# A change to a kernel

A Trainium2 kernel in raw Bass. Each change is traced through the code before it is run; then its result is given, and at the end why.

## The inputs

From the reference program:

~~~python
D_MODEL = 1024
BATCH = 1
SEQ = 512
DEPTH = 1
HEAD_DIM = 128
MIX_WIDTH = D_MODEL
GDN_WIDTH = MIX_WIDTH // 2
RET_WIDTH = MIX_WIDTH - GDN_WIDTH
GDN_HEADS = GDN_WIDTH // HEAD_DIM
RET_HEADS = RET_WIDTH // HEAD_DIM
SHORT_CONV = 4
FFN_CONV = 3
D_FF = ((8 * D_MODEL // 3 + 255) // 256) * 256
CHUNK = 64
RET_ROPE_BASE = 10000.0
EPS = 1e-6
IN_SPLITS = (GDN_WIDTH, GDN_WIDTH, GDN_WIDTH, GDN_WIDTH, GDN_HEADS, GDN_HEADS,
             RET_WIDTH, RET_WIDTH, RET_WIDTH, RET_WIDTH)
IN_COLS = 4 * GDN_WIDTH + 2 * GDN_HEADS + 4 * RET_WIDTH
DEPTH_2 = 2
HEAD_DIM_2 = 64
Q_HEADS = 8
KV_HEADS = 2
GROUP = Q_HEADS // KV_HEADS
ATTN_WIDTH = Q_HEADS * HEAD_DIM_2
KV_WIDTH = KV_HEADS * HEAD_DIM_2
WINDOW = 128
BLOCK = 128
POOL_WIDTH = D_MODEL - ATTN_WIDTH
POOL_WINDOWS = (2, 4, 8, 16)
POOL_GROUPS = len(POOL_WINDOWS)
POOL_GC = POOL_WIDTH // POOL_GROUPS
EVEN_IN = ATTN_WIDTH + 2 * KV_WIDTH + ATTN_WIDTH + POOL_WIDTH + POOL_WIDTH
CONV_WIDTH = D_MODEL
CONV_K = 31
def setup_inputs(seed=0):
    out = dict(first_inputs(seed))
    for name, value in second_inputs(seed + 1).items():
        if name != "x":
            out[name + "_2"] = value
    return out
def setup_inputs(seed=0):
    import zlib
    import numpy as np
    out = dict(_drawn_inputs(seed))
    spreads = {}
    factors = {'gdn_norm_w': 4.504, 'mlp_norm_w': 2.939, 'a_sinks_2': 3.802, 'c_ln_b_2': 4.766}
    for name, (base, spread) in spreads.items():
        noise = np.random.default_rng([zlib.crc32(name.encode()), seed]).standard_normal(out[name].shape)
        drawn = base * np.exp(spread * noise) if base else spread * noise
        out[name] = __import__('jax').numpy.asarray(drawn.astype(out[name].dtype))
    for name, factor in factors.items():
        out[name] = (out[name] * factor).astype(out[name].dtype)
    return out
~~~

## The kernel

This version passes the check below. Parts that the changes do not touch are left out, as marked.

~~~python
import math
from contextlib import ExitStack
import numpy as np
import concourse.bass as bass
from concourse import mybir
P = 128
S = 512
D = 1024
KT = D // P
NB = S // P
H = 4
GW = H * P
# ... lines 13 to 31 left out
MUL, ADD, SUB = ALU.mult, ALU.add, ALU.subtract
# ... lines 33 to 66 left out
SILU_AT = {3: [0], 4: [1], 5: [2], 6: [3], 7: [4], 8: [5], 9: [6], 10: [7], 11: [8, 9], 12: [10, 11]}
T_AT = min(LEVEL_AT)
QUADS = (U1, U2, U6, U7)
WIDE = (12, U8, U8 + 4)
def unit_half(n):
    for q in QUADS:
        if 0 <= n - 2 * q < 8:
            return q + (n - 2 * q) % 4, (n - 2 * q) // 4
    return n // 2, n % 2
def halves_when_done(u):
    for q in QUADS:
        if 0 <= u - q < 4:
            return 2 * q + 5 + u - q
    for q in WIDE:
        if 0 <= u - q < 4:
            return 2 * q + 8
    return 2 * u + 2
def wide(u):
    return any(0 <= u - q < 4 for q in WIDE)
def split_when_free(p):
    if p == U5 // 2:
        return 2 * U5 - 7
    return 4 * p - 2 if 2 * (p - 2) in QUADS else 4 * (p - 1)
def m7(n):
    return M7 + n + (1 if n > SHIFT_AFTER else 0)
def squares_before(st):
    return 8 * (st if st < 3 else st - 1)
def group(p):
    return p if 2 * p < U5 else p - U5 // 2 + U4 // 2 + DOWN_GROUPS
def slot(p):
    return group(p) % 2
def loads_of_group(r):
    n = 0
    for q in range(r % 2, r + 1, 2):
        n += 0 if q < 2 else 1 if q == 2 else 3 if group(U6 // 2) <= q < group(U7 // 2) else 2
    return n
def loads_before(p):
    return loads_of_group(group(p))
def down_half(n):
    if not 2 * U4 <= n < 2 * U5:
        return None
    j, r = divmod(n - 2 * U4, DOWN_HALVES)
    if j == 0:
        return 0, FIRST_PAIR[r][0], r
    return j, min(r // 4, 2), r % 4 if r < 8 else r - 8
def build(nc, a, const, out):
    ctx = ExitStack()
    with ctx:
        base = (nc.sbuf_base + 31) // 32 * 32
        def at(name, shape, dt, off):
            return nc.alloc_sbuf_tensor_at(name, shape, dt, offset=base + off)
        def sem(name):
            return ctx.enter_context(nc.semaphore(name))
        RAW = at("raw", [P, 2, KT, 256], F32, 0)
        WH = at("w_hi", [P, 4, 4, P], F32R, 16384)
        WL = at("w_lo", [P, 4, 4, P], F32R, 24576)
        XA = at("x_a", [P, KT, 2, S], F32R, 32768)
        AR = 65536
        G = 204800
        IDENT = at("ident", [P, P], F32, G)
        ONESR = at("ones", [P, P], F32R, G + 512)
        ONES = ONESR[:, :].bitcast(F32)
        RSTD = at("rstd", [P, S], F32, G + 1024)
        ACC = at("acc", [P, S], F32, G + 3072)
        PAR = at("params", [P, NPAR], F32, G + 5120)
        VEC = PAR[:, 0:NVEC]
        GCW = PAR[:, 88:136].rearrange("p (i t) -> p i t", i=4)
        MCW = PAR[:, 136:268].rearrange("p (i t) -> p i t", i=3)
        DCW = PAR[:, 272:520].rearrange("p (i t) -> p i t", i=CK)
        RCOL = at("rstd_col", [P, NB], F32, G + 7200)
        CB = at("const_bias", [P, 4], F32, G + 7232)
        KQ = at("kq", [P, H, 2, S], F32, AR)
        V = at("v", [P, H, S], F32, AR + 16384)
        RV = at("ret_v", [P, H, NB, P], F32, AR + 24576)
        XT = at("x_t", [P, KT, S], F32, AR + 16384)
        GT = at("gates", [P, 8, S], F32, AR + 32768)
        M = at("m", [P, NB * H, P], F32, AR + 32768)
        T = at("t", [P, NB * H, P], F32, AR + 40960)
        GUH = at("decay_steps_hi", [P, NB * H, P], F32R, AR + 40960)
        GUL = at("decay_steps_lo", [P, NB * H, P], F32R, AR + 32768)
# ... lines 147 to 153 stand in the diff
        LB = at("lb", [P, NB * H, P], F32, AR + 73728)
        RR = at("rr", [P, H, S], F32, AR + 73728)
        VB = at("vb", [P, H, P], F32, AR + 81920)
        KD = at("kd", [P, H, P], F32, AR + 86016)
        UU = at("uu", [P, H, P], F32, AR + 90112)
        QD = at("qd", [P, H, P], F32, AR + 92160)
        ST8 = at("state", [P, H, P], F32, AR + 94208)
        CS = at("cos_sin", [P, 2, S], F32, AR + 96256)
        DR = at("ret_decay", [P, H, S], F32, AR + 100352)
        RQ = at("rq", [P, 2, S], F32, AR + 108544)
        RK = at("rk", [P, 2, S], F32, AR + 112640)
        RS = at("ret_s", [P, NB, P], F32, AR + 116736)
        RKT = at("ret_k_by_token", [P, 3, P], F32, AR + 118784)
        RST = at("ret_state", [P, 3, P], F32, AR + 120320)
        RQX = at("ret_q_decayed", [P, 2, 3, P], F32, AR + 121856)
        SC = at("scratch", [P, 4, S], F32, AR + 124960)
        MASK = at("masks", [P, 3 * P + 6 * 64], F32, AR + 133152)
        AB = at("ab", [16, S], F32, AR + 136224)
        ABR = at("ab_raw", [P, KT, 8], F32, AR + 138272)
        SM = at("small", [P, 12, 16], F32, G + 7264)
        ABW = at("ab_hi_lo", [P, KT, 16], F32R, AR + 116736)
        ABT = SM[:, 0:2, :].rearrange("p a b -> p (a b)").rearrange("p (c e) -> p c e", e=8)
        UPPER = MASK[:, 0:P]
        LOWER = MASK[:, P:2 * P]
        BLOCK = MASK[:, 2 * P:3 * P]
        EYEB = MASK[:, 3 * P:3 * P + BK]
        BLOCK32 = MASK[:, 3 * P + BK:3 * P + BK + 32]
        DQ = at("blocks_cut", [P, NB * H, 32], F32, AR + 73728)
        DH = at("blocks_half", [P, NB * H, 16], F32, AR + 73728 + 2048)
        DB = at("blocks", [P, NB * H, BK], F32, AR + 73728 + 3072)
        XD = at("blocks_inv", [P, NB * H, BK], F32, AR + 73728 + 4096)
        XS = at("row_spread", [P, NB * H, BK], F32, AR + 73728 + 5120)
        XP = at("row_product", [P, NB * H, BK], F32, AR + 73728 + 6144)
        GG = SM[:, 2, :]
        SMR = at("small_r", [P, 12, 16], F32R, G + 7264)
        GGH = SMR[:, 5, :]
        GGL = SMR[:, 4, :]
        BETA = SM[:, 3, :]
        RKN = SM[:, 0, :]
        VBETA = SM[:, 1, :]
        KBETA = SM[:, 9, :]
        KSSQ = SM[:, 10, :]
        GC = SM[:, 4, :]
        EGC = SM[:, 5, :]
        BEN = SM[:, 6, :]
        KDC = SM[:, 7, :]
        SPR = SM[:, 8, :]
        SPM = SM[:, 9, :]
        SPB = SM[:, 10, :]
        ALD = SM[:, 11, 0:8]
        RES = at("res", [P, KT, S], F32, AR)
        XB = at("x_b", [P, KT, 2, S], F32R, AR + 16384)
        ACTS = at("mlp_act", [P, FT, 2, S], F32R, AR + 49152)
        XT2 = at("x_t2", [P, KT, S], F32, AR + 96256)
        SQ2 = at("sq2", [P, 2, S], F32, AR + 69632)
        XS2 = at("x_sums2", [P, 4, 2, 256], F32R, 32768 + 24576)
        XS3 = at("x_sums3", [P, 4, 2, 256], F32R, AR + 28672)
        XS4 = at("x_sums4", [P, 4, 2, 256], F32R, AR + 36864)
        XSUM = (ACTS[:, 0:4, :, 256:512], XS2[:, :, :, :], XS3[:, :, :, :], XS4[:, :, :, :])
        WSUM = at("w_sums", [P, 2, 4, P], F32, AR + 45056)
        XF = at("x_sums_f", [P, 5, 4, 256], F32, 32768)
        YSUM = at("y_sums", [P, 2, 256], F32, AR + 26624)
        CF = at("conv_f", [P, 4, S], F32, 32768 + 8256)
        PRODF = at("prod_f", [P, 2, S], F32, 32768 + 16448)
        SQ4B = at("sq4b", [P, 2, S], F32, AR + 16384)
        SQW = at("sq_weighted", [P, 2, S], F32, AR + 20480)
        ACCW = at("acc_weighted", [P, S], F32, AR + 24576)
        RFIN = at("rstd_final", [P, S], F32, AR + 26624)
        A3 = AR + 49152
        QS = at("q_s", [P, 4, S], F32, A3)
        KS = at("k_s", [P, S], F32, A3 + 8192)
        VS = at("v_s", [P, NB, P], F32, A3 + 10240)
        GA = at("ga", [P, 4, S], F32, A3 + 12288)
        GB = at("gb", [P, 4, S], F32, A3 + 20480)
        PL = at("pooled", [P, 4, S], F32, A3 + 28672)
        ALI = at("alibi", [P, QH, 256], F32, A3 + 36864)
        SB = at("scores", [P, 2, 4, 256], F32, A3 + 45056)
        PTS = at("probs_t", [P, 4, 2, P], F32, A3 + 53248)
        MIXF = at("mix_f", [P, 8, S], F32, A3 + 57344)
        PW = at("pool_w", [P, 4, P], F32, A3 + 73728)
        UPD = at("u_pad", [P, 3, S + 16], F32, A3 + 75776)
        ITAB = at("inv_cnt", [P, 4, 16], F32, A3 + 82112)
        AS = at("att_small", [P, 8, 8], F32, A3 + 82368)
# ... lines 237 to 256 left out
        PS = ctx.enter_context(nc.psum_tensor("ps", [P, 8, S], F32))
        MX = PS[:, 4:8, :]
# ... lines 259 to 292 left out
        g_copied, kssq_ready, rk_ready = sem("k_gram_copied"), sem("k_ssq_ready"), sem("k_1_over_norm")
        gu_ready, osq_added = sem("gu_ready"), sem("o_and_q_squares_added")
        gc_filled, gc_ready, lb_ready = sem("gc_filled"), sem("gc_ready"), sem("lb_ready")
        gcb_filled, eb_ready, x1_ready = sem("gcb_filled"), sem("eb_ready"), sem("x1_ready")
# ... lines 297 to 521 left out
        def _(gp):
            def split_lo(n, later=0):
                gp.wait_ge(w_hi, later + n + 1)
                nc.gpsimd.tensor_tensor(ring_half(WL, n), raw_half(n), f32(ring_half(WH, n)), SUB) \
# ... lines 526 to 530 left out
            nc.gpsimd.memset(CB[:, 0:1], EPS).then_inc(ones_ready, 1)
            nc.gpsimd.memset(CB[:, 1:2], EPS * EPS * P).then_inc(ones_ready, 1)
            nc.gpsimd.memset(CB[:, 2:3], 1.0).then_inc(ones_ready, 1)
            for k in range(KT):
# ... lines 535 to 538 left out
                ins = nc.gpsimd.tensor_tensor(first_ring(WL, k), first_raw(k), f32(first_ring(WH, k)), SUB)
# ... lines 540 to 570 left out
            def tap_parts_made():
# ... lines 572 to 582 left out
                nc.gpsimd.tensor_tensor(DCWL[:, 1:32, :], DCW[:, :, :], f32(DCWH[:, 1:32, :]), SUB) \
# ... lines 584 to 620 left out
        def _(act):
# ... lines 622 to 626 left out
            def step(ins):
                steps[0] += 1
                ins.then_inc(achain, 1)
                act.wait_ge(achain, steps[0])
# ... lines 631 to 660 left out
            def operand_hi(src, dst, scale):
                nc.scalar.activation(dst, src, ACT.Copy, scale=scale).then_inc(op_hi, 1)
# ... lines 663 to 669 left out
            def rstd(st, out=RSTD[:, :], summed=PS[:, 7, :]):
                act.wait_ge(stat_filled, st + 1)
                step(nc.scalar.activation(RSTD[:, :], summed, ACT.Ln, bias=CB[:, 0:1], scale=1.0 / D))
                nc.scalar.activation(out, RSTD[:, :], ACT.Exp, scale=-0.5).then_inc(rstd_ready, 1)
# ... lines 674 to 704 left out
                d = KQ[:, u % 4, u // 4, :] if u < 8 else V[:, u - 8, :]
                nc.scalar.activation(d, d, ACT.Silu).then_inc(silu_done, 1)
            def values(c):
                act.wait_ge(tok_filled, 2 * c + 2)
                for h in range(H):
                    nc.scalar.activation(VB[:, h, :], PS[:, 5, h * P:(h + 1) * P], ACT.Copy,
                                         scale=VBETA[:, 4 * c + h:4 * c + h + 1]).then_inc(tokv_ready, 1)
            def new_values(c):
                act.wait_ge(u_filled, c + 1)
                nc.scalar.activation(UU[:, :, :], PS[:, 7, :].rearrange("p (h v) -> p h v", h=H), ACT.Copy) \
                    .then_inc(u_ready, 1)
            def outputs(c):
                act.wait_ge(so_filled, 2 * c + 1)
                nc.scalar.activation(KQ[:, :, 1, c * P:(c + 1) * P],
                                     PS[:, 6, :].rearrange("p (h i) -> p h i", h=H), ACT.Copy) \
                    .then_inc(o_ready, 1)
            def output_squares(c, n):
                act.wait_ge(op_src, 4)
                act.wait_ge(o_ready, c + n)
                nc.scalar.activation(RR[:, :, c * P:(c + n) * P], KQ[:, :, 1, c * P:(c + n) * P], ACT.Square) \
                    .then_inc(rsq_ready, 1)
            def ret_out(h):
                act.wait_ge(dr_in, 16)
                act.wait_ge(rk_filled, RK_FILLED0 + 2 * h + 1)
                nc.scalar.activation(RKT[:, :, :].rearrange("p j d -> p (j d)"), PS[:, 4, 0:3 * P], ACT.Copy,
                                     scale=DR[:, h, 2 * P:2 * P + 1]).then_inc(rk_copied, 1)
                act.wait_ge(rk_filled, RK_FILLED0 + 2 * h + 2)
                nc.scalar.activation(RST[:, 0, :], PS[:, 7, 0:P], ACT.Copy).then_inc(rk_copied, 1)
                act.wait_ge(ro_filled, h + 1)
                nc.scalar.activation(RV[:, h, :, :].rearrange("p b i -> p (b i)"), PS[:, 6, :], ACT.Copy) \
                    .then_inc(ro_ready, 1)
            def ret_values():
                act.wait_ge(rcol_ready, 1)
                act.wait_ge(bank_free, 12)
                for b in range(NB):
                    if b < NB - 1:
                        act.wait_ge(rv_done, b + 1)
                    else:
                        act.wait_ge(half_done, halves_when_done(15))
                    nc.scalar.activation(RV[:, :, b, :], PS[:, b, :].rearrange("p (h d) -> p h d", h=H),
                                         ACT.Copy, scale=RCOL[:, b:b + 1]).then_inc(bank_free, 1)
            def copy_blocks():
                act.wait_ge(c2_in, 64)
                act.wait_ge(m_ready, 1)
                for r in range(0, P, 32):
                    nc.scalar.activation(DQ[r:r + 32, :, :], M[r:r + 32, :, r:r + 32], ACT.Copy) \
                        .then_inc(blocks_cut, 1)
                nc.scalar.activation(XD[:, :, :], EYEB.unsqueeze(1).broadcast_to([P, 16, BK]), ACT.Copy) \
                    .then_inc(blocks_cut, 1)
            def ret_norm(r):
                table(LN_EXP_SET)
                act.wait_ge(rssq_filled, r + 1)
                rr = RR[:, 2 * r:2 * r + 2, :]
                step(nc.scalar.activation(rr, MX[:, 0:2, :], ACT.Ln, bias=CB[:, 0:1], scale=1.0 / P))
                nc.scalar.activation(rr, rr, ACT.Exp, scale=-0.5).then_inc(rr_ready, 1)
            def ret_operand(h):
                act.wait_ge(op_src, h + 1)
                operand_hi(RV[:, h, :, :].rearrange("p b i -> p (b i)"), XA[:, h, 0, :], 1.0)
            for u in range(U1, U2):
                if u != 14:
                    if u == 15:
                        ret_values()
                    else:
                        split_first(u)
                    if u == 16:
                        copy_blocks()
                    if u == 26:
                        new_values(0)
                    split_second(u)
                for i in SILU_AT.get(u, ()):
                    tile_silu(i)
                if u == 12:
                    act.wait_ge(silu_done, 8)
                    table(LN_EXP_SET)
                    act.wait_ge(sp_in, 1)
                    step(nc.scalar.activation(SPM, SPM, ACT.Exp))
                    step(nc.scalar.activation(SPM, SPM, ACT.Ln, bias=CB[:, 2:3]))
                    step(nc.scalar.activation(ALD[:, 0:4], ALD[:, 0:4], ACT.Exp))
                    nc.scalar.activation(SPB, SPB, ACT.Exp, scale=-1.0).then_inc(sp_done, 1)
                    act.wait_ge(g_filled, 1)
# ... lines 785 to 798 stand in the diff
                    act.wait_ge(dmm_ready, 1)
                    nc.scalar.activation(T[:, :, :], T[:, :, :], ACT.Exp).then_inc(dexp, 1)
                    act.wait_ge(dmm_ready, 2)
                    nc.scalar.activation(M[:, :, :], M[:, :, :], ACT.Exp, scale=-1.0).then_inc(dexp, 1)
                if u in RET_GAP:
                    ret_out(RET_GAP.index(u))
                if u == 24:
                    values(0)
                if u == 25:
                    act.wait_ge(ro_ready, 4)
                    nc.scalar.activation(RR[:, :, :], RV[:, :, :, :].rearrange("p h b i -> p h (b i)"),
                                         ACT.Square).then_inc(rsq_ready, 1)
                    ret_norm(0)
                    act.wait_ge(ro_filled, 4)
                    act.wait_ge(qk_filled, 1)
                    nc.scalar.activation(QSQ[:, :, :], KQ[:, :, 1, :], ACT.Square, scale=P * EPS ** 0.5) \
                        .then_inc(rsq_ready, 1)
                if u == 26:
                    values(1)
                    outputs(0)
                if u == 27:
                    ret_norm(1)
                if u == 28:
                    new_values(1)
                    values(2)
                    outputs(1)
                if u == 29:
                    act.wait_ge(bank_free, M1 + 28)
                    nc.scalar.activation(GT[:, 0:4, :], GT[:, 0:4, :], ACT.Silu).then_inc(gate_done, 1)
                if u == 30:
                    new_values(2)
                    values(3)
                    outputs(2)
                if u == 31:
                    output_squares(0, 3)
                    act.wait_ge(half_done, 2 * U2 - 1)
                    ret_operand(0)
                    ret_operand(1)
                    new_values(3)
                    ret_operand(2)
                    ret_operand(3)
                    outputs(3)
                    output_squares(3, 1)
                    act.wait_ge(bank_free, M1 + 32)
                    nc.scalar.activation(GT[:, 4:8, :], GT[:, 4:8, :], ACT.Silu).then_inc(gate_done, 1)
            table(LN_EXP_SET)
            split_hi(2 * U2 + 2)
            split_hi(2 * U2 + 3)
            def head_rstd(h):
                act.wait_ge(rssq_filled, 2 + h + 1)
                step(nc.scalar.activation(RR[:, h, :], MX[:, h, :], ACT.Ln, bias=CB[:, 1:2], scale=1.0 / P))
                nc.scalar.activation(RR[:, h, :], RR[:, h, :], ACT.Exp, scale=-0.5).then_inc(rr_ready, 1)
            def head_operand(h):
                act.wait_ge(op_src, 4 + h + 1)
                operand_hi(KQ[:, h, 1, :], XA[:, 4 + h, 0, :], 1.0)
            head_rstd(0)
            head_rstd(1)
            split_hi(2 * U2 + 4)
            head_operand(0)
            split_hi(2 * U2 + 5)
            head_rstd(2)
            head_operand(1)
            head_rstd(3)
            split_hi(2 * U2 + 6)
            head_operand(2)
            split_hi(2 * U2 + 7)
            head_operand(3)
            def from_residual(k):
                act.wait_ge(bank_free, M2 + k + 1)
                operand_hi(RES[:, k, :], XB[:, k, 0, :], vec("mlp_norm_w", k))
                square(1, k, RES[:, k, :], SQ2[:, k % 2, :])
            for u in range(U2, U3):
                k = u - U2
                splits(u)
                if k >= 1:
                    from_residual(k - 1)
            from_residual(KT - 1)
            split_hi(2 * U3 + 3)
            stat(1)
            table(SILU_SET)
# ... lines 879 to 900 left out
            def from_down(k):
# ... lines 902 to 906 left out
                nc.scalar.activation(SQW[:, k % 2, :], RES[:, k, :], ACT.Square, scale=vec("final_norm_w", k)) \
# ... lines 908 to 929 left out
            def final_rstd():
                table(LN_EXP_SET)
                act.wait_ge(stat_filled, 3)
                step(nc.scalar.activation(RFIN[:, :], PS[:, 7, :], ACT.Ln, bias=CB[:, 0:1], scale=1.0 / D))
                nc.scalar.activation(RFIN[:, :], RFIN[:, :], ACT.Exp, scale=-0.5).then_inc(rstd_ready, 1)
            def pre0_deviation():
                act.wait_ge(pre0_mean, 1)
                step(nc.scalar.activation(RSTD[:, :], ACCW[:, :], ACT.Ln, bias=CB[:, 0:1]))
                nc.scalar.activation(RSTD[:, :], RSTD[:, :], ACT.Exp, scale=-0.5).then_inc(pre0_rstd, 1)
            def probs(j):
                act.wait_ge(sc_ready, j + 1)
                lo = P if j < 2 else 0
                for t in range(4):
                    nc.scalar.activation(SB[:, j % 2, t, lo:256], SB[:, j % 2, t, lo:256], ACT.Exp,
                                         bias=AS[:, 1, t:t + 1], accum_out=AS[:, 2, t:t + 1]) \
                        .then_inc(p_exp, 1)
                nc.scalar.activation(AS[:, 3, 0:4], AS[:, 3, 0:4], ACT.Exp).then_inc(p_exp, 1)
            for u in range(U5, U6):
# ... lines 948 to 976 left out
                if j == 9:
# ... lines 978 to 980 left out
                    for g in range(4):
                        nc.scalar.activation(PL[:, g, :], MX[:, g, :], ACT.Copy,
                                             scale=vec("pool_scale", g)).then_inc(py_taken, 1)
# ... lines 984 to 1065 left out
            def ln_tile(k):
                act.wait_ge(ln_in, k + 1)
                nc.scalar.activation(CV[:, k, :], CV[:, k, :], ACT.Silu, bias=vec("ln_b", k),
                                     scale=vec("ln_g", k)).then_inc(ln_done, 1)
# ... lines 1070 to 1072 left out
            for n in range(24):
# ... lines 1074 to 1078 left out
                if n >= 4:
                    if n - 1 < 16 and n % 2 == 0:
                        gated(n // 2 - 1)
                    if n == SUMS_AFTER + 1:
                        act.wait_ge(lnsum_filled, 1)
                        nc.scalar.activation(ACC[:, :], OFFSUM, ACT.Square, scale=1.0 / D).then_inc(mean_squared, 1)
                    if n - 1 >= 16:
                        gate_silu(n - 1)
                if n == SUMS_AFTER + 1:
                    table(LN_EXP_SET)
                    act.wait_ge(var_ready, 1)
                    step(nc.scalar.activation(LOGVAR, ACC[:, :], ACT.Ln, bias=CB[:, 0:1]))
                    nc.scalar.activation(RLN, LOGVAR, ACT.Exp, scale=-0.5).then_inc(rstd_ready, 1)
# ... lines 1092 to 1132 left out
            def deviation(b):
                act.wait_ge(yss_ready, 1)
                act.wait_ge(ysq_done, NB + b + 1)
                nc.scalar.activation(AS[:, 2, b:b + 1], AS[:, 0, 4 + b:5 + b], ACT.Sqrt, bias=AS[:, 1, b:b + 1],
                                     scale=1.0 / D).then_inc(ysd_ready, 1)
# ... lines 1138 to 1154 left out
        def _(dve):
# ... lines 1156 to 1158 left out
            def step(ins):
                steps[0] += 1
                ins.then_inc(dchain, 1)
                dve.wait_ge(dchain, steps[0] if late[0] is None else late[0] + steps[0])
            def tile_done(u):
                dve.wait_ge(half_done, halves_when_done(u))
            def operand_lo(f, src, dst_lo, dst_hi, scale=1.0):
                dve.wait_ge(op_hi, f + 1)
                v.scalar_tensor_tensor(out=dst_lo, in0=src, scalar=scale, in1=f32(dst_hi), op0=MUL, op1=SUB) \
# ... lines 1168 to 1176 left out
            MX16 = MX.rearrange("p b (h i) -> p (b h) i", h=H)
            def lastdim(ap):
                return ap.unsqueeze(2).broadcast_to([P, 16, P])
# ... lines 1180 to 1219 left out
            def level(l):
# ... lines 1221 to 1235 left out
                for c in range(NB):
                    dve.wait_ge(txp_filled, n + c + 1)
                    u_ = half(TT[0:i1, 4 * c:4 * c + 4, :], 1)
                    v.tensor_tensor(u_, u_, part(4 + c, 256), SUB).then_inc(upd_done, 1)
            def level_by_halves(l):
# ... lines 1241 to 1247 left out
                for c in range(NB):
                    dve.wait_ge(txp_filled, n + c + 1)
                    for r in (slice(0, 64), slice(64, P)):
                        u_ = TT[r, 4 * c:4 * c + 4, r].rearrange("p h (b two s) -> p h b two s", two=2, s=s) \
                            [:, :, :, 1, :]
                        ins = v.tensor_tensor(u_, u_, PS[r, 4 + c, 256:256 + P]
                                              .rearrange("p (h b s) -> p h b s", h=H, s=s), SUB)
                    ins.then_inc(upd_done, 1)
            def inverse_transposed():
                dve.wait_ge(t2_ready, 1)
                for c in range(NB):
                    v.transpose(TT[:, 4 * c:4 * c + 4, :], T[:, 4 * c:4 * c + 4, :]).then_inc(tt_ready, 1)
            def level_blocks(l):
                dve.wait_ge(upd_done, 4 * (l - FIRST_LEVEL))
                if l == 3:
                    for c in range(NB):
                        v.transpose(T[:, 4 * c:4 * c + 4, :], TT[:, 4 * c:4 * c + 4, :]).then_inc(t_taken, 1)
                if l == 4:
                    for r in (slice(0, 32), slice(64, 96)):
                        v.transpose(T[r, :, r], TT[r, :, r]).then_inc(t_taken, 1)
                if l == 5:
                    lo, hi = slice(0, 32), slice(32, 64)
                    v.transpose(T[hi, :, lo], TT[lo, :, hi]).then_inc(t_taken, 1)
                    v.transpose(T[hi, :, hi], TT[hi, :, hi]).then_inc(t_taken, 1)
            def by_block(ap):
                return ap.rearrange("p (b c) -> p b c", c=BK).unsqueeze(1).broadcast_to([P, 16, P // BK, BK])
            def cut_blocks():
# ... lines 1275 to 1279 left out
                step(v.tensor_tensor(XD[:, :, 0:1], XD[:, :, 0:1], DB[:, :, 0:1], SUB))
            def eliminate(k):
# ... lines 1282 to 1287 left out
                step(v.tensor_tensor(XD[:, :, 0:w], XD[:, :, 0:w], XP[:, :, 0:w], SUB))
            def ret_scores(h):
                if h == 0:
                    dve.wait_ge(dr_in, 16)
                dve.wait_ge(rs_filled, 4 * h + 4)
                for c in (0, 2):
                    v.tensor_tensor(RS[:, c:c + 2, :], PS[:, 5, c * P:(c + 2) * P].rearrange("p (c i) -> p c i", c=2),
                                    DR[:, h, 0:P].unsqueeze(1).broadcast_to([P, 2, P]), MUL).then_inc(rs_ready, 2)
                dve.wait_ge(rk_filled, RK_FILLED0 + 2 * h + 2)
                dve.wait_ge(rk_copied, RK_COPIED0 + 2 * h + 2)
                for c in (1, 2):
                    if c == 2:
                        dve.wait_ge(rs_ready, 6 * h + 5)
                    v.scalar_tensor_tensor(out=RST[:, c, :], in0=RST[:, c - 1, :],
                                           scalar=float((1.0 - 2.0 ** (-5 - h)) ** P),
                                           in1=PS[:, 7, c * P:(c + 1) * P], op0=MUL, op1=ADD).then_inc(rs_ready, 1)
            def keys(c):
                kt = PS[:, 4, :].rearrange("p (h d) -> p h d", h=H)
                dve.wait_ge(tok_filled, 2 * c + 1)
                if c > 0:
                    state(c - 1)
                v.tensor_tensor(KD[:, :, :], kt, KDC[:, 4 * c:4 * c + 4].unsqueeze(2)
                                .broadcast_to([P, H, P]), MUL).then_inc(tokk_ready, 1)
                if c > 0:
                    v.tensor_tensor(QD[:, :, :], KQ[:, :, 1, c * P:(c + 1) * P],
                                    EB[:, 4 * c:4 * c + 4, :], MUL).then_inc(qd_ready, 1)
            def state(c):
                dve.wait_ge(so_filled, 2 * c + 2)
                for h in range(H):
                    ps = PS[:, 7, h * P:(h + 1) * P]
                    if c == 0:
                        ins = v.tensor_copy(ST8[:, h, :], ps)
                    else:
                        ins = v.scalar_tensor_tensor(out=ST8[:, h, :], in0=ST8[:, h, :],
                                                     scalar=EB[:, 4 * c + h, P - 1:P], in1=ps,
                                                     op0=MUL, op1=ADD)
                ins.then_inc(s_ready, 1)
            def corrected(c):
                dve.wait_ge(tokv_ready, 4 * (c + 1))
                dve.wait_ge(ks_filled, c)
                for h in range(H):
                    ins = v.scalar_tensor_tensor(out=VB[:, h, :], in0=PS[:, 6, h * P:(h + 1) * P],
                                                 scalar=BEN[:, 4 * c + h:4 * c + h + 1], in1=VB[:, h, :],
                                                 op0=MUL, op1=ADD)
                ins.then_inc(vb_corrected, 1)
            def add_output_squares(c, n):
                dve.wait_ge(rsq_ready, 3 if c == 0 else 4)
                q = QSQ[:, :, c * P:(c + n) * P]
                v.tensor_tensor(q, q, RR[:, :, c * P:(c + n) * P], ADD).then_inc(osq_added, 1)
            for u in range(U1, U2):
                if u == 4:
                    dve.wait_ge(ab_filled, 1)
                    v.tensor_tensor(AB[:, :], PS[0:16, 7, :], RSTD[0:16, :], MUL).then_inc(ab_rows, 1)
                if u == 8:
                    dve.wait_ge(abt_filled, 1)
                    dve.wait_ge(c2_in, 64)
                    abt = PS[:, 7, 0:64].rearrange("p (c two e) -> p c two e", two=2, e=8)
                    step(v.tensor_copy(ABT, abt[:, :, 0, :]))
                    step(v.tensor_tensor(ABT, ABT, abt[:, :, 1, :], ADD))
                    v.tensor_copy(RCOL[:, :], PS[:, 6, 0:NB]).then_inc(rcol_ready, 1)
                    spm, spr, spb = (x.rearrange("p (c h) -> p c h", h=H) for x in (SPM, SPR, SPB))
                    step(v.tensor_tensor(spr, ABT[:, :, 0:4],
                                         ALD[:, 4:8].unsqueeze(1).broadcast_to([P, NB, H]), ADD))
                    step(v.scalar_tensor_tensor(out=SPM, in0=SPR, scalar=-1.0, in1=SPR, op0=MUL, op1=ALU.min))
                    step(v.tensor_scalar(SPR, SPR, 0.0, None, ALU.max))
                    v.tensor_copy(spb, ABT[:, :, 4:8]).then_inc(sp_in, 1)
                if u == 12:
                    dve.wait_ge(sp_done, 1)
                    gg = GG.rearrange("p (c h) -> p c h", h=H)
                    spr = SPR.rearrange("p (c h) -> p c h", h=H)
                    step(v.tensor_tensor(SPR, SPR, SPM, ADD))
                    step(v.scalar_tensor_tensor(out=gg, in0=spr, scalar=-1.0,
                                                in1=ALD[:, 0:4].unsqueeze(1).broadcast_to([P, NB, H]),
                                                op0=MUL, op1=MUL))
                    step(v.tensor_scalar(SPB, SPB, 1.0, None, ADD))
                    step(v.reciprocal(BETA, SPB))
                    step(v.tensor_copy(GGH, GG))
                    step(v.tensor_tensor(GGL, GG, f32(GGH), SUB))
                    v.tensor_tensor(GUH[:, :, :], UPPER.unsqueeze(1).broadcast_to([P, 16, P]), lastdim(f32(GGH)),
                                    MUL).then_inc(gu_ready, 1)
                    v.tensor_tensor(GUL[:, :, :], UPPER.unsqueeze(1).broadcast_to([P, 16, P]), lastdim(f32(GGL)),
                                    MUL).then_inc(gu_ready, 1)
# ... lines 1370 to 1389 stand in the diff
                if u == 14:
                    dve.wait_ge(dexp, 1)
                    v.tensor_tensor(T[:, :, :], T[:, :, :], UPPER.unsqueeze(1).broadcast_to([P, 16, P]), MUL) \
                        .then_inc(dt_ready, 1)
                    dve.wait_ge(lb_ready, 1)
                    dve.wait_ge(dexp, 2)
                    step(v.tensor_tensor(M[:, :, :], M[:, :, :], LB[:, :, :], MUL))
                    v.tensor_tensor(M[:, :, :], GRAM[:, :, :], M[:, :, :], MUL).then_inc(m_ready, 1)
                if u == 16:
                    dve.wait_ge(m_ready, 1)
                    dve.wait_ge(dt_ready, 1)
                    v.tensor_copy(KDC.unsqueeze(2), T[:, :, P - 1:P])
                    dve.wait_ge(qk_filled, 1)
                    v.tensor_tensor(QKT[:, :, :], MX16, T[:, :, :], MUL).then_inc(qkt_ready, 1)
                    cut_blocks()
                    tile_done(16)
                    rotate_first(16)
                    for k in range(1, BK - 1):
                        eliminate(k)
                    dve.wait_ge(qkt_ready, 1)
                    v.tensor_tensor(T[:, :, :].rearrange("p a (b c) -> p a b c", c=BK),
                                    XD[:, :, :].unsqueeze(2).broadcast_to([P, 16, P // BK, BK]),
                                    by_block(BLOCK), MUL).then_inc(t2_ready, 1)
                if u in LEVEL_AT:
                    level(LEVEL_AT[u])
                if u in RET_GAP:
                    ret_scores(RET_GAP.index(u))
                if u + 1 in LEVEL_AT and u in LEVEL_AT:
                    level_blocks(LEVEL_AT[u + 1])
                if u in (24, 26, 28, 30):
                    keys((u - 24) // 2)
                if u == 31:
                    corrected(3)
                    add_output_squares(0, 3)
                    for h in range(H):
                        operand_lo(8 + h, RV[:, h, :, :].rearrange("p b i -> p (b i)"), XA[:, h, 1, :],
                                   XA[:, h, 0, :])
                if not 12 <= u < 16 and not 17 <= u < 24:
                    tile_done(u)
                if u == 0:
                    dve.wait_ge(rstd_ready, 1)
                if u < 12:
                    conv_tile(u)
                elif u < 16:
                    pass
                elif u < 24:
                    if u == 19:
                        inverse_transposed()
                    for n in ROTATED_AT.get(u, ()):
                        tile_done(n)
                        if n > 16 and (n, u) != (21, 23):
                            rotate_first(n)
                        if (n, u) != (21, 22):
                            rotate_second(n)
                else:
                    v.tensor_tensor(GT[:, u - 24, :], PS[:, u % 4, :], RSTD[:, :], MUL).then_inc(bank_free, 1)
                if u == 1:
                    dve.wait_ge(ab_in, 16)
                    v.tensor_copy(ABW[:, :, 0:8], ABR[:, :, :]).then_inc(ab_split, 1)
                    dve.wait_ge(ab_split, 1)
                    v.tensor_tensor(ABW[:, :, 8:16], ABR[:, :, :], f32(ABW[:, :, 0:8]), SUB).then_inc(ab_split, 1)
                if u in (27, 29):
                    corrected((u - 25) // 2)
                if u == 29:
                    dve.wait_ge(rr_ready, 2)
                    for h in range(H):
                        o = RV[:, h, :, :].rearrange("p b i -> p (b i)")
                        step(v.tensor_tensor(o, o, RR[:, h, :], MUL))
                        if h == 0:
                            dve.wait_ge(gate_done, 1)
                        v.tensor_tensor(o, o, GT[:, h, :], MUL).then_inc(op_src, 1)
            add_output_squares(3, 1)
            dve.wait_ge(gate_done, 2)
            for h in range(H):
                o = KQ[:, h, 1, :]
                v.scalar_tensor_tensor(out=o, in0=o, scalar=vec("gdn_norm_w"), in1=GT[:, 4 + h, :],
                                       op0=MUL, op1=MUL).then_inc(head_gated, 1)
            for h in range(H + 1):
                if h < H:
                    dve.wait_ge(rr_ready, 2 + h + 1)
# ... lines 1470 to 1490 left out
            with dve.Fori(0, 11) as i:
# ... lines 1492 to 1511 left out
                for j in range(2):
# ... lines 1513 to 1515 left out
                    v.tensor_tensor(act_lo, PRODF[:, j, :], f32(act_hi), SUB).then_inc(ff_lo, 1)
# ... lines 1517 to 1522 left out
            def x_sum_lo(i):
                dve.wait_ge(xsum_hi, i + 1)
                v.tensor_tensor(XSUM[i][:, :, 1, :], XF[:, (1, 4, 2, 0)[i], :, :], f32(XSUM[i][:, :, 0, :]), SUB) \
                    .then_inc(xsum_lo, 1)
            def w_sums(j):
# ... lines 1528 to 1533 left out
                v.tensor_tensor(WSUM[:, 1, :, :], WSUM[:, 0, :, :], w11, SUB).then_inc(wsum_ready, 1)
                v.tensor_tensor(w21, w11, w21, SUB).then_inc(wsum_ready, 1)
            def last_w_sum(j):
# ... lines 1537 to 1539 left out
                v.tensor_tensor(WSUM[:, 0, :, :], RAW[:, g % 2, 4:8, 0:P], WSUM[:, 1, :, :], SUB) \
# ... lines 1541 to 1562 left out
            step(v.tensor_tensor(XF[:, 2, :, :], XF[:, 3, :, :], XF[:, 1, :, :], SUB))
            v.tensor_tensor(XF[:, 1, :, :], XF[:, 1, :, :], XF[:, 0, :, :], SUB).then_inc(xsum_f, 1)
            dve.wait_ge(xsum_f, 1)
            v.tensor_tensor(XF[:, 4, :, :], XF[:, 3, :, :], XF[:, 1, :, :], SUB).then_inc(xsum_f, 1)
# ... lines 1567 to 1570 left out
            v.tensor_tensor(XF[:, 0, :, :], XF[:, 0, :, :], XF[:, 4, :, :], SUB).then_inc(xsum_f, 1)
# ... lines 1572 to 1598 left out
            def scores(j):
# ... lines 1600 to 1609 left out
                step(v.tensor_tensor(AS[:, 3, 0:4], sink, AS[:, 0, 0:4], SUB))
# ... lines 1611 to 1619 left out
            def pool(g):
# ... lines 1621 to 1626 left out
                step(v.scalar_tensor_tensor(out=PL[:, g, :], in0=src[:, 16:], scalar=0.5 ** (g + 1),
                                            in1=UPD[:, 0, 16:], op0=MUL, op1=SUB))
                step(v.tensor_tensor(src[:, 16:32], src[:, 16:32], ITAB[:, g, :], MUL))
                v.tensor_tensor(PL[:, g, 0:16], src[:, 16:32], UPD[:, 0, 16:32], SUB).then_inc(pool_ready, 1)
# ... lines 1631 to 1706 left out
            def glu(k):
# ... lines 1708 to 1719 left out
                v.tensor_tensor(GL[:, k % 2, HEAD:], GLU[:, k % 2, :], f32(GH[:, k % 2, HEAD:]), SUB) \
# ... lines 1721 to 1737 left out
            def center(k):
                dve.wait_ge(dchain, steps[0])
                dve.wait_ge(cv_ready, k + 1)
                v.scalar_tensor_tensor(out=CV[:, k, :], in0=CV[:, k, :], scalar=vec("dw_b", k), in1=MEAN,
                                       op0=ADD, op1=SUB).then_inc(centered, 1)
# ... lines 1743 to 1754 left out
            def ln_statistics():
                dve.wait_ge(lnsum_filled, 2)
                dve.wait_ge(mean_squared, 1)
                step(v.scalar_tensor_tensor(out=ACC[:, :], in0=PS[:, 6, :], scalar=1.0 / D, in1=ACC[:, :],
                                            op0=MUL, op1=SUB))
# ... lines 1760 to 1852 left out
        def _(pe):
# ... lines 1854 to 2102 left out
            def level(l):
# ... lines 2104 to 2108 left out
                for c in range(NB):
# ... lines 2110 to 2118 left out
                    for h in range(H):
                        a_ = 4 * c + h
                        if l == 5:
                            ins = mm(PS[0:64, 4 + c, h * 64:(h + 1) * 64], M[64:P, a_, 0:64],
                                     half(TT[64:P, a_, :], 1), start=True, stop=True)
                        else:
                            for r in halves:
                                ins = mm(PS[r, 4 + c, h * 32:(h + 1) * 32], M[r, a_, r],
                                         half(TT[r, a_, r], 1), start=True, stop=True)
# ... lines 2128 to 2156 left out
            def new_values(c):
# ... lines 2158 to 2161 left out
                for h in range(H):
                    ins = mm(PS[:, 7, h * P:(h + 1) * P], TT[:, 4 * c + h, :], VB[:, h, :], start=True, stop=True)
# ... lines 2164 to 2190 left out
            for u in range(U1, U2):
# ... lines 2192 to 2228 left out
                if u == 13:
                    pe.wait_ge(g_copied, 1)
                    pe.wait_ge(gu_ready, 2)
                    mm(PS[:, 4, 0:16], UPPER, GG, start=True, stop=True).then_inc(gc_filled, 1)
                    for c in (1, 2, 3, 0):
                        if c == 0:
                            pe.wait_ge(gc_ready, 1)
# ... lines 2236 to 2240 left out
                if u == 14:
                    pe.wait_ge(x1_ready, 1)
                    pe.wait_ge(eb_ready, 2)
# ... lines 2244 to 2526 left out
~~~

## The check

Each version is built for the chip and then run in the instruction-level simulator with its race detector on. The run must end, and the outputs must be finite and agree with the reference within bounds. A version can fail by a data race, a semaphore race, a deadlock, NaN or inf, wrong values, a read of memory that it has not written, or a refusal by the build. The simulator fills memory that was never written with NaN and refuses most reads of bytes that still belong to an earlier tile.

## Change 1, to the kernel above

~~~diff
--- before.py
+++ after.py
@@ -147,7 +147,7 @@
         TT = at("tt", [P, NB * H, P], F32, AR + 49152)
         QKT = at("qkt", [P, NB * H, P], F32, AR + 57344)
         GRAM = at("k_gram", [P, NB * H, P], F32, AR + 57344)
-        DIAG = at("k_gram_diagonal", [P, NB * H, P], F32, AR + 65536)
+        DIAG = at("k_gram_diagonal", [P, NB * H, P], F32, AR + 73728)
         QSQ = at("q_sq_and_o_sq", [P, H, S], F32, AR + 112640)
         EB = at("eb", [P, NB * H, P], F32, AR + 65536)
         XZ = at("xz", [P, NB, H, P], F32, AR + 73728)
@@ -785,14 +785,14 @@
                     nc.scalar.activation(GRAM[:, :, :].rearrange("p a i -> p (a i)"),
                                          MX.rearrange("p b s -> p (b s)"), ACT.Copy).then_inc(g_copied, 1)
                 if u == 13:
-                    act.wait_ge(kssq_ready, 1)
-                    step(nc.scalar.activation(RKN, KSSQ, ACT.Ln, bias=CB[:, 0:1]))
-                    nc.scalar.activation(RKN, RKN, ACT.Exp, scale=-0.5).then_inc(rk_ready, 1)
                     act.wait_ge(gc_ready, 1)
                     nc.scalar.activation(EGC, GC, ACT.Exp).then_inc(eb_ready, 1)
                     act.wait_ge(gcb_filled, 1)
                     nc.scalar.activation(EB[:, :, :].rearrange("p a i -> p (a i)"),
                                          MX.rearrange("p b s -> p (b s)"), ACT.Exp).then_inc(eb_ready, 1)
+                    act.wait_ge(kssq_ready, 1)
+                    step(nc.scalar.activation(RKN, KSSQ, ACT.Ln, bias=CB[:, 0:1]))
+                    nc.scalar.activation(RKN, RKN, ACT.Exp, scale=-0.5).then_inc(rk_ready, 1)
                     split_hi(31)
                     split_hi(32)
                     split_hi(33)
@@ -1370,20 +1370,20 @@
                     dve.wait_ge(g_copied, 1)
                     step(v.tensor_tensor(DIAG[:, :, :], GRAM[:, :, :],
                                          IDENT[:, :].unsqueeze(1).broadcast_to([P, 16, P]), MUL))
+                    dve.wait_ge(gc_filled, 1)
+                    v.tensor_copy(GC, PS[:, 4, 0:16]).then_inc(gc_ready, 1)
                     v.tensor_reduce(KSSQ, DIAG[:, :, :], AX.X, ADD).then_inc(kssq_ready, 1)
                 if u == 13:
-                    dve.wait_ge(gc_filled, 1)
-                    v.tensor_copy(GC, PS[:, 4, 0:16]).then_inc(gc_ready, 1)
                     v.tensor_tensor(CS[:, 0, :], CS[:, 0, :], RSTD[:, :], MUL)
                     step(v.tensor_tensor(CS[:, 1, :], CS[:, 1, :], RSTD[:, :], MUL))
+                    dve.wait_ge(eb_ready, 2)
+                    dve.wait_ge(gc_ready, 1)
+                    v.tensor_tensor(TT[:, :, :], MX16, lastdim(GC), SUB).then_inc(x1_ready, 1)
                     dve.wait_ge(rk_ready, 1)
                     step(v.tensor_tensor(VBETA, BETA, RKN, MUL))
                     v.tensor_tensor(KBETA, VBETA, RKN, MUL).then_inc(gb_ready, 1)
                     dve.wait_ge(gb_ready, 1)
-                    dve.wait_ge(eb_ready, 1)
                     step(v.scalar_tensor_tensor(out=BEN, in0=KBETA, scalar=-1.0, in1=EGC, op0=MUL, op1=MUL))
-                    dve.wait_ge(eb_ready, 2)
-                    v.tensor_tensor(TT[:, :, :], MX16, lastdim(GC), SUB).then_inc(x1_ready, 1)
                     dve.wait_ge(x1_ready, 1)
                     v.tensor_scalar(T[:, :, :], TT[:, :, :], 0.0, None, ALU.min).then_inc(dmm_ready, 1)
                     v.tensor_scalar(M[:, :, :], TT[:, :, :], 0.0, None, ALU.max).then_inc(dmm_ready, 1)
~~~

### Trace

1. The diff, in order.
 - `DIAG` moves from `AR + 65536` to `AR + 73728`.
 - ACT, u == 13: the `kssq_ready` wait, Ln, Exp and `rk_ready` move behind the `EGC` and `EB` exponentials.
 - DVE, u == 12: the `gc_filled` wait and the copy PS bank 4 -> `GC` (`gc_ready`) move in front of the `KSSQ` reduce.
 - DVE, u == 13: `TT = MX16 - GC` (`x1_ready`) moves ahead of the `rk_ready` wait. `eb_ready >= 2` moves with it, a `gc_ready` wait is added, and the `eb_ready >= 1` wait goes.

2. Address of `DIAG`. 16*128*4 = 8192 bytes, so the new range is AR+73728..81920. `GRAM` is 57344..65536 and `EB` is 65536..73728. `DIAG` now touches neither, and the end of memory does not move. It does share bytes with `XZ`, `LB`, `RR` and the block buffers `DQ`, `DH`, `DB`, `XD`, `XS`, `XP`.

3. Do later writers of that range wait for the reduce? `copy_blocks` waits `m_ready`, which DVE gives at u == 14, after it passed `rk_ready`; ACT reached `rk_ready` through `kssq_ready`, which sits on the reduce. `RR` is written at u == 25. Both are ordered. The writer of `LB` is left out. `gb_ready` is signalled on `KBETA` and depends on `rk_ready`, so an `LB` made from `KBETA` follows the reduce; that dependence cannot be read in the printed lines. Users of `XZ` are also left out.

4. Was the old `DIAG` place the reason for the old ACT order? `EB` formerly overwrote `DIAG`, so it needed the reduce to have finished first. Now `EB` is written after only `gc_ready` and `gcb_filled`, possibly while the reduce still runs. The ranges 65536..73728 and 73728..81920 are disjoint, so no race arises there.

5. DVE at u == 12: `DIAG` is written under `step`, so it has completed before the GC copy and reduce. Does the copy damage anything? `GC` is `SM[:, 4]`, the bytes of `GGL`. PE waits `gu_ready >= 2` before `mm(PS[:, 4, 0:16], UPPER, GG...)`, and DVE waits `gc_filled`; the `GUL` product that read `GGL` is therefore complete. `KSSQ` is row 10, separate from row 4, and shares with `SPB`, whose last reader `reciprocal` was stepped. `EGC` is row 5, shared with `GGH`; the same `gu_ready` chain covers it.

6. Can the earlier `gc_filled` wait hang? PE needs `g_copied >= 1` and `gu_ready >= 2`, both available before the wait. Between the old and new places DVE had only the reduce: `tile_done` is skipped for 12 <= u < 16 and the branch is `pass`. A cycle would need PE to wait on `kssq_ready` or a successor before `gc_filled`. The printed u == 13 lines ask only for `g_copied` and `gu_ready`; what earlier PE lines ask is left out.

7. The chain by values: `gc_filled` 1 -> DVE `gc_ready` 1 -> ACT `EGC` (`eb_ready` 1). PE passes `gc_ready` for c = 0 and gives `gcb_filled`; ACT writes `EB` (`eb_ready` 2). DVE, meanwhile, has issued the reduce and both `CS` products, and waits `eb_ready >= 2`. ACT then waits `kssq_ready >= 1`, already due from the reduce, and gives `rk_ready`. DVE writes `TT`, passes `rk_ready`, and goes on. No engine waits on a later event of its own.

8. PSUM: `TT` reads `MX16`, banks 4..7. ACT reads the same banks for `EB`. The Trainium skill's PSUM page says even two readers on one bank and quadrant collide; `eb_ready >= 2` on the ACT instruction holds DVE back. PE at u == 14 waits for both `x1_ready` and `eb_ready >= 2` before going on, so both readers are finished.

9. Read-after-write on DVE: the skill's VectorE page warns that the drain does not protect it. `GC` is covered by the added `gc_ready >= 1`. `TT` is followed by `x1_ready >= 1` before the min and max. `BEN` reads `KBETA` behind `gb_ready`, and `EGC` behind `eb_ready >= 2`, which includes the first increment; both increments come from ACT. The removed wait loses nothing.

10. `T` and `M` overwrite `GUH` and `GUL`. PE's reads end at `gcb_filled`, carried by `eb_ready` 2. `x1_ready` no longer implies `VBETA`, `KBETA` and `BEN`. ACT reads `VBETA` at u == 24, far behind `dmm_ready`, which DVE signals after the stepped `VBETA` and `BEN`. `corrected` reads `BEN` on DVE itself, after its `step`. The `CS` products still precede both `x1_ready` and `gb_ready`, with a step after them.

11. Values: Ln and Exp run in the set already loaded, on the same operands. `RKN`, `GC`, `EB` and `TT` keep their formulas.

12. Weighing. No fault follows from the printed lines. The riskiest access is the `DIAG` write and reduce at AR+73728, shared with `LB`; it closes if the hidden writer follows `gb_ready`, which comes after `kssq_ready`. The `EB` write during the reduce closes on the moved address. The forecast is a pass, with residual doubt over the hidden `LB` and `XZ` users.

Verdict before the run: it passes the check (chance of passing: 85 in 100).

### Result

The version passed the check.

## Why change 1 passed

A near version failed with a data race:

~~~text
RaceCondition: Single-core race (core 0)
WRITE(eb_74) without proper synchronization with prior op READ(k_gram_diagonal_72) which is DVE instruction #98, but this WRITE is only synchronized with DVE instructions through #97.
Prior Instruction I-2860 : DVE TensorReduce out=[dt.float32@small_95_set+160:[[192, 128], [1, 16]]] in=[dt.float32@k_gram_diagonal_72_set:[[2048, 128], [128, 16], [1, 128]]] op=AluOpType.add axis=AxisListType.X  update:S[k_ssq_ready]++1
Current Instruction I-1208 : ACT Activation wait:S[gcb_filled]>=1 out=[dt.float32@eb_74_set:[[2048, 128], [1, 2048]]] in=[dt.float32@ps_set+2048:[[4096, 128], [1, 2048]], 0, 1, 0] func=ActivationFunctionType.Exp  update:S[eb_ready]++1
~~~

From that version to this one:

~~~diff
--- before.py
+++ after.py
@@ -148,5 +148,5 @@
         QKT = at("qkt", [P, NB * H, P], F32, AR + 57344)
         GRAM = at("k_gram", [P, NB * H, P], F32, AR + 57344)
-        DIAG = at("k_gram_diagonal", [P, NB * H, P], F32, AR + 65536)
+        DIAG = at("k_gram_diagonal", [P, NB * H, P], F32, AR + 73728)
         QSQ = at("q_sq_and_o_sq", [P, H, S], F32, AR + 112640)
         EB = at("eb", [P, NB * H, P], F32, AR + 65536)
~~~

The easiest break was ACT's `EB` exponential against DVE's reduce of `DIAG`. The change puts `v.tensor_copy(GC, PS[:, 4, 0:16])` before `v.tensor_reduce(KSSQ, DIAG[:, :, :], AX.X, ADD)`, and on ACT moves `act.wait_ge(kssq_ready, 1)` behind `EB`. `EB` then has behind it `gc_ready` and `gcb_filled`, neither of which implies that the reduce has finished.

The line that keeps it right is `DIAG = at(..., AR + 73728)`. `EB` covers AR+65536 to AR+73728 and `DIAG` AR+73728 to AR+81920, 8192 bytes each, so they do not meet.

The near version differs only there: `DIAG` stayed at AR+65536, exactly the bytes of `EB`. Its message names WRITE(eb_74) against READ(k_gram_diagonal_72), with the reduce as DVE #98 and the write synchronized only through #97; #97 is likely the `GC` copy. The kernel before the change shared those bytes too, but ACT waited for `kssq_ready` before `EB`, and DVE signalled `gc_ready` after the reduce.

The deciding rule comes from the message and the code: an overwrite must be ordered after every read of the same bytes. The new range also overlaps later buffers. `copy_blocks` is ordered through `m_ready`; the writers of `LB` and `XZ` are not printed.

On a chip. No chip run of this version is shown, and a pass in the simulator leaves that open.

The trace in hindsight. The forecast was right. Step 4 decided it: it named the old overlap, the lost wait and the disjoint new ranges, which is what the near version's race shows. Step 3 left the `LB` and `XZ` writers open because their lines are left out, and step 6 left open what earlier PE lines wait for. The clean run settles these for the simulator: no race on the new range was reported and no wait hung. Step 12 ranked the unseen `LB` users as riskiest and `EB` second; the near version's run shows the `EB` pair as the one that the address move protects.

To carry over. When a wait is moved behind a write, or a signal ahead of a read, look for buffers placed at the same offset whose only ordering was that wait, and check that they were moved apart. Then check the later users of the new range as well.
